# Top-k indexed attention block followed by a gated state-space block

A Trainium2 kernel in Tile, and a series of changes to it. Each change is traced through the code, then its result is given.

The kernel walks a flat list `units`, each with four matmul steps, and computes every projection as three F32R products of high and low parts. Weights arrive by DMA into three `raw` buffers, those of the first five tiles into `T` tiles, and are split by the Scalar and Vector engines `LEAD = 3` units ahead into `T` tiles. Matmul results land in eight PSUM `banks` of tag `s` and are drained by `evac` generators. Generators started with `spawn` are advanced by `step_threads`, so norms, indexing, attention heads and state-space steps are traced between matmul units. The schedule is manual: instructions keep the traced order on each engine, and semaphores come from the tracked reads and writes of each tile.

## The inputs

The reference program's inputs, by name, type and shape:

~~~text
x: float32 [1, 512, 2048]
norm_w: float32 [2, 2048]
a_w_in: float32 [1, 2048, 9296]
a_w_out: float32 [1, 2048, 2048]
rel_bias: float32 [32, 16]
b_w_in: float32 [1, 2048, 10304]
b_conv_w: float32 [1, 4, 6144]
b_conv_b: float32 [1, 6144]
b_dt_bias: float32 [1, 64]
b_a_log: float32 [1, 64]
b_d: float32 [1, 64]
b_norm_w: float32 [1, 4096]
b_w_out: float32 [1, 4096, 2048]
final_norm_w: float32 [2048]
~~~

## The kernel

This version passes the check below.

~~~python
import math
from contextlib import ExitStack
import numpy as np
import concourse.bass as bass
import concourse.tile as tile
from concourse import mybir
from concourse._compat import with_exitstack
F32 = mybir.dt.float32
F32R = mybir.dt.float32r
AF = mybir.ActivationFunctionType
ALU = mybir.AluOpType
AX = mybir.AxisListType.X
P = 128
S = 512
D = 2048
KD = D // P
NB = S // P
HA = 16
HI = 64
TOPK = 128
EPS = 1e-6
INNER = 4096
KI = INNER // P
HB = 64
G = 8
STATE = 128
LEAD = 3
HOP = 2
WARM = 12
NEG = -1e30
FILL = -1e37
GONE = -3e38
C_NW0, C_NW1, C_FW, C_BNW, C_CW, C_CB, C_D = 0, 16, 32, 48, 80, 272, 320
NCOLS = 352
@with_exitstack
def kernel_body(
    ctx: ExitStack,
    tc: tile.TileContext,
    xT: bass.AP,
    wa: bass.AP,
    wav: bass.AP,
    wai: bass.AP,
    wao: bass.AP,
    wb: bass.AP,
    wbd: bass.AP,
    wbo: bass.AP,
    cols_in: bass.AP,
    heads_in: bass.AP,
    rel_in: bass.AP,
    onehot_in: bass.AP,
    outT: bass.AP,
):
    nc = tc.nc
    ve, sc, te, gp, sy = nc.vector, nc.scalar, nc.tensor, nc.gpsimd, nc.sync
    const = ctx.enter_context(tc.tile_pool(name="const", bufs=1))
    raw_pool = ctx.enter_context(tc.tile_pool(name="raw", bufs=3))
    slots = ctx.enter_context(tc.tile_pool(name="slots", bufs=86))
    small = ctx.enter_context(tc.tile_pool(name="small", bufs=24))
    banks = ctx.enter_context(tc.tile_pool(name="banks", bufs=8, space=bass.MemoryType.PSUM))
    dram = ctx.enter_context(tc.tile_pool(name="dram", bufs=1, space=bass.MemoryType.DRAM))
    ctx.enter_context(tc.manual_schedule())
    def T(name, dt=F32):
        return slots.tile([P, S], dt, tag="u", name=name)
    def SM(name, n=4):
        return small.tile([P, 4], F32, tag="sm", name=name)[:, :n]
    def PS(name):
        return banks.tile([P, S], F32, tag="s", name=name)
    def f(ap):
        return ap.bitcast(F32)
    def mul(out, a, b):
        ve.tensor_tensor(out=out, in0=a, in1=b, op=ALU.mult)
    def add(out, a, b):
        ve.tensor_tensor(out=out, in0=a, in1=b, op=ALU.add)
    def sub(out, a, b):
        ve.tensor_tensor(out=out, in0=a, in1=b, op=ALU.subtract)
    def split(hi, lo, src):
        sc.copy(out=hi, in_=src)
        yield HOP
        sub(lo, src, f(hi))
    def split_scaled(name, src, col):
        hi, lo = T(name + "h", F32R), T(name + "l", F32R)
        sc.activation(out=hi, in_=src, func=AF.Copy, scale=col)
        yield HOP
        ve.scalar_tensor_tensor(out=lo, in0=src, scalar=col, in1=f(hi), op0=ALU.mult, op1=ALU.subtract)
        return hi, lo
    ones = const.tile([P, P], F32, name="ones")
    ve.memset(ones, 1.0)
    warm = PS("warm")
    for _ in range(WARM):
        te.matmul(warm[:, :P], ones, ones, start=True, stop=True)
    cols = const.tile([P, NCOLS], F32, name="cols")
    heads = const.tile([HB, 2], F32, name="heads")
    sy.dma_start(out=cols, in_=cols_in)
    ve.tensor_scalar(out=cols[:, C_CW:C_D], in0=cols[:, C_CW:C_D], scalar1=0.5, scalar2=None, op0=ALU.mult)
    def col(base, k):
        return cols[:, base + k : base + k + 1]
    ident = const.tile([P, P], F32, name="ident")
    tri = const.tile([P, P], F32, name="tri")
    cmax = const.tile([P, P], F32, name="cmax")
    m0 = const.tile([P, P], F32, name="m0")
    ve.memset(cmax, 3e38)
    ve.memset(m0, 0.0)
    gp.affine_select(out=ident, in_=ones, pattern=[[1, P]], compare_op=ALU.is_equal, fill=0.0,
                     base=0, channel_multiplier=-1)
    gp.affine_select(out=tri, in_=ones, pattern=[[1, P]], compare_op=ALU.is_ge, fill=0.0,
                     base=0, channel_multiplier=-1)
    gp.affine_select(out=cmax, in_=cmax, pattern=[[-1, P]], compare_op=ALU.is_ge, fill=FILL,
                     base=0, channel_multiplier=1)
    gp.affine_select(out=m0, in_=m0, pattern=[[-1, P]], compare_op=ALU.is_ge, fill=NEG,
                     base=0, channel_multiplier=1)
    rbc = const.tile([P, S], F32, name="rbc")
    rcol = const.tile([P, 4], F32, name="rcol")
    qscale = const.tile([P, 4], F32, name="qscale")
    iwc = const.tile([P, NB, HA], F32, name="iwc")
    dt_tok = const.tile([P, NB, HB], F32, name="dt_tok")
    aloc = const.tile([P, NB, HB], F32, name="aloc")
    dtd = const.tile([P, 2, HB], F32, name="dtd")
    negA = const.tile([HB, 1], F32, name="negA")
    threads = []
    now = [0]
    def spawn(gen, delay=1):
        threads.append([now[0] + delay, gen])
    def run(gen):
        if gen is not None:
            spawn(gen, 0)
            step_threads()
    def step_threads():
        for th in list(threads):
            while th[0] <= now[0]:
                try:
                    th[0] = now[0] + max(next(th[1]) or 1, 1)
                except StopIteration:
                    threads.remove(th)
                    break
    class Dense:
        def __init__(self, src, ncol, nk, operand, evac, t0=0, t1=S, packed=False, early=None,
                     order=None, keep=(), given=None):
            self.order = list(order or range(nk // 4))
            self.keep, self.given = keep, given
            self.src, self.ncol, self.nk, self.operand, self.evac = src, ncol, nk, operand, evac
            self.t0, self.t1, self.packed, self.early = t0, t1, packed, early
            self.raw = {}
            self.w = {}
        def load(self, c, eng=sy):
            r = raw_pool.tile([P, 16 * P], F32, tag="raw", name="raw")
            src = self.src if self.nk == 16 else self.src[c]
            eng.dma_start(out=r[:, : 16 * self.ncol], in_=src.rearrange("p k j -> p (k j)"))
            n = 4 * self.ncol
            for u in range(4):
                self.raw[4 * c + u] = r[:, u * n : (u + 1) * n]
        def load_unit(self, u, eng):
            r = T("rawu")
            eng.dma_start(out=r, in_=self.src[:, 4 * u : 4 * u + 4].rearrange("p k j -> p (k j)"))
            self.raw[u] = r
        def split_hi(self, u):
            n = 4 * self.ncol
            if self.given and u in self.given.keep:
                return
            if self.packed:
                w = T("wp", F32R).rearrange("p (k j) -> p k j", k=4)
                self.w[u] = [w[:, :, : self.ncol], w[:, :, self.ncol : 2 * self.ncol], w[:, :, : 2 * self.ncol]]
            else:
                self.w[u] = [T(nm, F32R)[:, :n].rearrange("p (k j) -> p k j", k=4) for nm in ("wh", "wl")]
            sc.copy(out=self.w[u][0], in_=self.raw[u].rearrange("p (k j) -> p k j", k=4))
        def split_lo(self, u):
            if self.given and u in self.given.keep:
                return
            hi, lo = self.w[u][:2]
            sub(lo, self.raw.pop(u).rearrange("p (k j) -> p k j", k=4), f(hi))
        def mm(self, u, kk):
            first = u == self.order[0] and kk == 0
            if first:
                self.acc = PS("acc")
            ts, m = slice(self.t0, self.t1), self.ncol
            out = self.acc[:, : self.t1 - self.t0]
            held = self.given.w if self.given and u in self.given.keep else self.w
            w = [a[:, kk] for a in held[u]]
            k = 4 * u + kk
            xh, xl = self.operand(k)
            last = u == self.order[-1] and kk == 3
            if self.packed:
                te.matmul(out[: 2 * m], w[2], xh[:, ts], start=first, stop=last, skip_group_check=True)
                te.matmul(out[:m], w[0], xl[:, ts], start=False, stop=last, skip_group_check=True)
            else:
                te.matmul(out[:m], w[0], xh[:, ts], start=first, stop=False)
                te.matmul(out[:m], w[0], xl[:, ts], start=False, stop=False)
                te.matmul(out[:m], w[1], xh[:, ts], start=False, stop=last)
            if kk == 3 and u not in self.keep:
                del held[u]
            if last:
                run(self.evac(out if self.packed else out[:m]))
    class TokenMajor:
        given, early = None, None
        def __init__(self, src, operand, evac):
            self.src, self.operand, self.evac, self.nk = src, operand, evac, 64
            self.raw, self.w = {}, {}
        def load(self, c, eng=sy):
            r = raw_pool.tile([P, 16 * P], F32, tag="raw", name="raw")
            eng.dma_start(out=r, in_=self.src[c].rearrange("p k j -> p (k j)"))
            for u in range(4):
                self.raw[4 * c + u] = r[:, u * S : (u + 1) * S]
        def split_hi(self, u):
            self.w[u] = [T("wh", F32R), T("wl", F32R)]
            sc.copy(out=self.w[u][0], in_=self.raw[u])
        def split_lo(self, u):
            sub(self.w[u][1], self.raw.pop(u), f(self.w[u][0]))
        def mm(self, u, b):
            if u == 0 and b == 0:
                self.acc = [PS("acc") for _ in range(NB)]
            wh, wl = self.w[u]
            xh, xl = self.operand(u)
            bs, out = slice(b * P, (b + 1) * P), self.acc[b]
            te.matmul(out, xh[:, bs], wh, start=u == 0, stop=False)
            te.matmul(out, xh[:, bs], wl, start=False, stop=False)
            te.matmul(out, xl[:, bs], wh, start=False, stop=u == 15)
            if b == NB - 1:
                del self.w[u]
            if u == 15:
                run(self.evac(out, b))
    tiles = []
    units = []
    hooks = {}
    def dense(src, ncol, nk, operand, evac, **kw):
        d = Dense(src, ncol, nk, operand, evac, **kw)
        tiles.append(d)
        if d.early is None:
            for u in d.order:
                units.append((d, u))
        return d
    def at_unit(idx, fn):
        hooks.setdefault(idx, []).append(fn)
    def rms_chain(acc, count, want_cols, done):
        ss = PS("ss")
        for b in range(NB):
            te.matmul(ss[:, b : b + 1], acc[:, b * P : (b + 1) * P], ones[:, 0:1], start=True, stop=True)
        r = yield from rsqrt_cols(ss[:, :4], count)
        yield 4
        bc = PS("bc")
        for b in range(NB):
            te.matmul(bc[:, b * P : (b + 1) * P], r[:, b : b + 1].to_broadcast([P, P]), ident,
                      start=True, stop=True)
        ve.tensor_copy(out=rbc, in_=bc)
        if want_cols:
            ve.tensor_copy(out=rcol, in_=r)
        if done:
            done()
    def rsqrt_cols(ss, count):
        n = ss.shape[1]
        v, r, t = SM("v", n), SM("r", n), SM("t", n)
        ve.tensor_scalar(out=v, in0=ss, scalar1=1.0 / count, scalar2=EPS, op0=ALU.mult, op1=ALU.add)
        sc.activation(out=t, in_=v, func=AF.Sqrt)
        yield HOP
        ve.reciprocal(out=r, in_=t)
        mul(t, v, r)
        mul(t, t, r)
        ve.tensor_scalar(out=t, in0=t, scalar1=-0.5, scalar2=1.5, op0=ALU.mult, op1=ALU.add)
        mul(r, r, t)
        return r
    class SquareSum:
        def __init__(self):
            self.acc = None
        def push(self, x):
            q = T("sq")
            sc.activation(out=q, in_=x, func=AF.Square)
            yield HOP
            if self.acc is None:
                self.acc = q
            else:
                add(self.acc, self.acc, q)
    xf, xhl = {}, {}
    def load_x(k, eng):
        xf[k] = T("x")
        eng.dma_start(out=xf[k], in_=xT[k])
    def prep_x(k):
        xhl[k] = yield from split_scaled("x", xf[k], col(C_NW0, k))
    opA = lambda k: xhl[k]
    sum0 = SquareSum()
    def square_x():
        for k in range(KD):
            yield from sum0.push(xf.pop(k))
            yield 1
        yield 4
        yield from rms_chain(sum0.acc, D, True, after_rms0)
    def after_rms0():
        ve.tensor_scalar(out=qscale, in0=rcol, scalar1=P ** -0.5, scalar2=None, op0=ALU.mult)
    bias_scr = dram.tile([HA, P * 385], F32, name="bias_scr")
    def bias_setup():
        rel, oh = T("rel"), T("oh")
        sy.dma_start(out=rel[:32, :HA], in_=rel_in)
        sy.dma_start(out=oh[:32, :384], in_=onehot_in)
        yield 16
        r = PS("r")
        te.matmul(r[:HA, :384], rel[:32, :HA], oh[:32, :384], start=True, stop=True)
        rs, c0 = T("rs"), SM("c0", 1)
        ve.tensor_copy(out=c0[:HA], in_=r[:HA, 0:1])
        ve.tensor_scalar(out=rs[:HA, :384], in0=r[:HA, :384], scalar1=c0[:HA], scalar2=None, op0=ALU.subtract)
        dst = bias_scr.rearrange("h (p m) -> h p m", m=385)[:, :, 0:384]
        sy.dma_start(out=dst, in_=rs[:HA, None, :384].to_broadcast([HA, P, 384]))
    def bias_load(h):
        b = T("bias")
        src = bias_scr[h : h + 1, 127 : 127 + P * 384]
        src = src.rearrange("o (p m) -> (o p) m", m=384)[:, 0:256]
        sy.dma_start(out=b[:, :256], in_=src)
        return b[:, :256]
    iqhl = {}
    ikhl = []
    score = {}
    sel = {}
    def evac_iq(t):
        def go(ps):
            a, b = T("iqa", F32R), T("iqb", F32R)
            for q, h, l in ((a, slice(0, HI), slice(HI, P)), (b, slice(HI, P), slice(0, HI))):
                sc.copy(out=q[h, :384], in_=ps[h])
                yield HOP
                sub(q[l, :384], ps[h], f(q[h, :384]))
            iqhl[t] = (a, b)
        return go
    def evac_idx(ps):
        ik, iw = T("ik"), T("iw")
        mul(ik[:HI], ps[:HI], rbc[:HI])
        mul(iw[HI : HI + HA], ps[HI : HI + HA], rbc[HI : HI + HA])
        hi, lo = T("ikh", F32R), T("ikl", F32R)
        yield 1
        yield from split(hi[:HI], lo[:HI], ik[:HI])
        sy.dma_start(out=f(hi[HI:]), in_=f(hi[:HI]))
        sy.dma_start(out=f(lo[HI:]), in_=f(lo[:HI]))
        ikhl.extend([hi, lo])
        spawn(index_thread(iw), 14)
    def index_thread(iw):
        pt = PS("iwt")
        for b in range(NB):
            te.transpose(pt[:, b * HA : (b + 1) * HA], iw[HI : HI + HA, b * P : (b + 1) * P],
                         ident[HI : HI + HA, HI : HI + HA])
        ve.tensor_tensor(out=iwc, in0=pt[:, : NB * HA].rearrange("p (b h) -> p b h", h=HA),
                         in1=rcol[:, :, None].to_broadcast([P, NB, HA]), op=ALU.mult)
        ve.tensor_scalar(out=iwc, in0=iwc, scalar1=(HA * HI) ** -0.5, scalar2=None, op0=ALU.mult)
        yield 1
        hi, lo = ikhl
        for i in range(1, NB):
            w = (i + 1) * P
            s = T("score")
            score[i] = s
            for h in range(HA):
                q = iqhl[h // 2][h % 2]
                r = slice((h % 2) * HI, (h % 2 + 1) * HI)
                qs = slice((i - 1) * P, i * P)
                ps = PS("dots")
                te.matmul(ps[:, :w], q[:, qs], hi[:, :w], start=True, stop=False)
                te.matmul(ps[:, :w], q[r, qs], lo[r, :w], start=False, stop=True)
                rl = T("relu")
                yield 1
                sc.activation(out=rl[:, :w], in_=ps[:, :w], func=AF.Relu)
                yield HOP
                if h == 0:
                    ve.tensor_scalar(out=s[:, :w], in0=rl[:, :w], scalar1=iwc[:, i, h : h + 1], scalar2=None,
                                     op0=ALU.mult)
                else:
                    ve.scalar_tensor_tensor(out=s[:, :w], in0=rl[:, :w], scalar=iwc[:, i, h : h + 1],
                                            in1=s[:, :w], op0=ALU.mult, op1=ALU.add)
            dg = s[:, i * P : w]
            ve.tensor_tensor(out=dg, in0=dg, in1=cmax, op=ALU.min)
            spawn(topk_thread(i, w))
        iqhl.clear()
        ikhl.clear()
    def topk_thread(i, w):
        s = score.pop(i)
        for r in range(TOPK // 8):
            m8 = small.tile([P, 8], F32, tag="m8", name="m8")
            ve.max(out=m8, in_=s[:, :w])
            ve.match_replace(out=s[:, :w], in_to_replace=m8, in_values=s[:, :w], imm_value=GONE)
            yield i + 1
        ve.tensor_scalar(out=s[:, :w], in0=s[:, :w], scalar1=-2e38, scalar2=NEG, op0=ALU.is_gt, op1=ALU.mult)
        sel[i] = s
    silu_g, o_wait, og, oghl = {}, {}, {}, {}
    qhl, khl, vhl, bias_t = {}, {}, {}, {}
    def silu_from(ps, out):
        zr, t = T("zr"), T("th")
        ve.scalar_tensor_tensor(out=zr, in0=ps, scalar=0.5, in1=rbc, op0=ALU.mult, op1=ALU.mult)
        yield 1
        sc.activation(out=t, in_=zr, func=AF.Tanh)
        yield HOP
        ve.scalar_tensor_tensor(out=out, in0=t, scalar=1.0, in1=zr, op0=ALU.add, op1=ALU.mult)
    def evac_g(h):
        def go(ps):
            s = T("silug")
            yield from silu_from(ps, s)
            if h in o_wait:
                o = o_wait.pop(h)
                mul(o, o, s)
                og[h] = o
            else:
                silu_g[h] = s
        return go
    def evac_q(h):
        def go(ps):
            hi, lo = T("qh", F32R), T("ql", F32R)
            bias_t[h] = bias_load(h)
            yield from split(hi, lo, ps)
            qhl[h] = (hi, lo)
        return go
    def evac_k(h):
        def go(ps):
            kf, hi, lo = T("kf"), T("kh", F32R), T("kl", F32R)
            mul(kf, ps, rbc)
            yield 1
            yield from split(hi, lo, kf)
            khl[h] = (hi, lo)
            spawn(head_thread(h), 3)
        return go
    def evac_v(grp):
        def go(ps, b):
            hi, lo = T("vh", F32R), T("vl", F32R)
            vhl[grp, b] = (hi, lo)
            sc.activation(out=hi, in_=ps, func=AF.Copy, scale=rcol[:, b : b + 1])
            yield HOP
            ve.scalar_tensor_tensor(out=lo, in0=ps, scalar=rcol[:, b : b + 1], in1=f(hi), op0=ALU.mult,
                                    op1=ALU.subtract)
        return go
    def head_thread(h):
        qh, ql = qhl.pop(h)
        kh, kl = khl.pop(h)
        bias = bias_t.pop(h)
        la, lb, lc = T("la"), T("lb"), T("lc")
        prob = {3: la, 0: lb[:, :P], 2: lb[:, P:], 1: lc[:, : 2 * P]}
        for grp in ((3,), (2, 0), (1,)):
            ps = PS("sps")
            for i in grp:
                w = (i + 1) * P
                o = ps[:, P:] if i == 2 else ps[:, :w]
                qs = slice(i * P, w)
                te.matmul(o, qh[:, qs], kh[:, :w], start=True, stop=False)
                te.matmul(o, qh[:, qs], kl[:, :w], start=False, stop=False)
                te.matmul(o, ql[:, qs], kh[:, :w], start=False, stop=True)
            yield 2
            for i in grp:
                w = (i + 1) * P
                o = ps[:, P:] if i == 2 else ps[:, :w]
                l = prob[i]
                nm, sm = SM("nm", 1), SM("sm", 1)
                ve.scalar_tensor_tensor(out=l[:, :w], in0=o, scalar=qscale[:, i : i + 1],
                                        in1=(sel[i][:, :w] if i else m0), op0=ALU.mult, op1=ALU.add)
                if i:
                    add(l[:, w - 2 * P : w], l[:, w - 2 * P : w], bias)
                else:
                    add(l[:, :P], l[:, :P], bias[:, P:])
                yield 1
                ve.tensor_reduce(out=nm, in_=l[:, :w], op=ALU.max, axis=AX, negate=True)
                yield 1
                sc.activation(out=l[:, :w], in_=l[:, :w], func=AF.Exp, bias=nm, accum_out=sm)
                yield HOP
                ve.reciprocal(out=sm, in_=sm)
                ve.tensor_scalar(out=l[:, :w], in0=l[:, :w], scalar1=sm, scalar2=None, op0=ALU.mult)
            yield 1
        yield 2
        pt = {}
        for grp in ((0,), (1, 3), (2,)):
            ps = PS("ptp")
            n = 0
            hi, lo = T("pth", F32R), T("ptl", F32R)
            for j in grp:
                for i in range(j, NB):
                    te.transpose(ps[:, n + (i - j) * P : n + (i - j + 1) * P],
                                 prob[i][:, j * P : (j + 1) * P], ident)
                w = (NB - j) * P
                pt[j] = (hi[:, n : n + w], lo[:, n : n + w])
                n += w
            yield 2
            yield from split(hi[:, :n], lo[:, :n], ps[:, :n])
            yield 1
        yield 3
        o = PS("av")
        for j in range(NB):
            hs = slice((h % 4) * P, (h % 4 + 1) * P)
            vh, vl = vhl[h // 4, j]
            ph, pl = pt[j]
            te.matmul(o[:, j * P :], vh[:, hs], ph, start=j == 0, stop=False, skip_group_check=True)
            te.matmul(o[:, j * P :], vh[:, hs], pl, start=False, stop=False, skip_group_check=True)
            te.matmul(o[:, j * P :], vl[:, hs], ph, start=False, stop=j == NB - 1, skip_group_check=True)
            if h % 4 == 3:
                del vhl[h // 4, j]
        res = T("og")
        yield 2
        if h in silu_g:
            mul(res, o, silu_g.pop(h))
            og[h] = res
        else:
            sc.copy(out=res, in_=o)
            o_wait[h] = res
    def og_convert_thread():
        for h in range(HA):
            while h not in og:
                yield 1
            x = og.pop(h)
            hi, lo = T("ogh", F32R), T("ogl", F32R)
            yield from split(hi, lo, x)
            oghl[h] = (hi, lo)
        sel.clear()
    x1_scr = dram.tile([KD, P, S], F32, name="x1_scr")
    xres, x1hl = {}, {}
    sum1 = SquareSum()
    def res_load(src, j):
        xres[j] = T("xres")
        sy.dma_start(out=xres[j], in_=src[j])
    def evac_oa(j):
        def go(ps):
            x1 = xres.pop(j)
            add(x1, x1, ps)
            sy.dma_start(out=x1_scr[j], in_=x1)
            if j + 2 < KD:
                res_load(xT, j + 2)
            if j < KD - 1:
                yield 1
            x1hl[j] = yield from split_scaled("x1", x1, col(C_NW1, j))
            yield from sum1.push(x1)
            if j == KD - 1:
                oghl.clear()
                spawn(rms_chain(sum1.acc, D, False, None), 8)
        return go
    r_scr = dram.tile([HB, 768], F32, name="r_scr")
    dt_ready = [False]
    def evac_dt(ps):
        H = slice(0, HB)
        v, v2 = T("dtv")[H], T("dtl")[H]
        sc.copy(out=v2, in_=ps[HB:])
        yield HOP
        add(v, v2, ps[H])
        mul(v, v, rbc[H])
        yield 2
        ve.tensor_scalar(out=v, in0=v, scalar1=heads[:, 0:1], scalar2=None, op0=ALU.add)
        a, u, z, w, pz = T("a")[H], T("uu")[H], T("z")[H], T("w")[H], T("pz")[H]
        yield 1
        sc.activation(out=a, in_=v, func=AF.Abs)
        yield 1
        sc.activation(out=u, in_=a, func=AF.Exp, scale=-1.0)
        yield HOP
        ve.tensor_scalar(out=z, in0=u, scalar1=2.0, scalar2=None, op0=ALU.add)
        for c in range(2 * NB):
            yield 2
            ve.reciprocal(out=w[:, c * 64 : (c + 1) * 64], in_=z[:, c * 64 : (c + 1) * 64])
        yield 2
        mul(z, u, w)
        mul(w, z, z)
        yield 2
        ve.tensor_scalar(out=pz, in0=w, scalar1=1.0 / 15, scalar2=1.0 / 13, op0=ALU.mult, op1=ALU.add)
        for c in (11, 9, 7, 5, 3, 1):
            mul(pz, pz, w)
            ve.tensor_scalar(out=pz, in0=pz, scalar1=1.0 / c, scalar2=None, op0=ALU.add)
            yield 3
        mul(pz, pz, z)
        ve.tensor_scalar(out=v, in0=v, scalar1=0.0, scalar2=None, op0=ALU.max)
        yield 3
        dt = T("dt")[H]
        ve.scalar_tensor_tensor(out=dt, in0=pz, scalar=2.0, in1=v, op0=ALU.mult, op1=ALU.add)
        sc.activation(out=negA, in_=heads[:, 1:2], func=AF.Exp)
        yield HOP
        ve.tensor_scalar(out=negA, in0=negA, scalar1=-1.0, scalar2=None, op0=ALU.mult)
        ad, one = a, u
        ve.tensor_scalar(out=ad, in0=dt, scalar1=negA, scalar2=None, op0=ALU.mult)
        ve.memset(one, 1.0)
        yield 3
        scans = []
        for c in range(NB):
            t = T("scan")[H]
            n = S - c * P
            ve.tensor_tensor_scan(out=t[:, :n], data0=one[:, :n], data1=ad[:, c * P :], initial=0.0,
                                  op0=ALU.mult, op1=ALU.add)
            scans.append(t)
            yield 2
        r0, r1, r2, r3 = scans
        for o, src in ((0, r0[:, : 2 * P]), (256, r2[:, : 2 * P]), (512, r1[:, :P]), (640, r3[:, :P])):
            sy.dma_start(out=r_scr[:, o : o + src.shape[1]], in_=src)
        yield 8
        pt = PS("dtp")
        for c in range(NB):
            te.transpose(pt[:, c * HB : (c + 1) * HB], dt[:, c * P : (c + 1) * P], ident[H, H])
            te.transpose(pt[:, 256 + c * HB : 256 + (c + 1) * HB], scans[c][:, :P], ident[H, H])
        yield 2
        ve.tensor_copy(out=dt_tok, in_=pt[:, :256].rearrange("p (c h) -> p c h", h=HB))
        ve.tensor_copy(out=aloc, in_=pt[:, 256:].rearrange("p (c h) -> p c h", h=HB))
        end = PS("end")
        for c, last in ((0, 2 * P - 1), (1, P - 1)):
            te.matmul(end[:, c * HB : (c + 1) * HB], scans[c][:, last : last + 1].to_broadcast([HB, P]), ident[H, H],
                      start=True, stop=True)
        yield 2
        ve.tensor_tensor(out=dtd, in0=end[:, : 2 * HB].rearrange("p (c h) -> p c h", h=HB), in1=aloc[:, :2],
                         op=ALU.subtract)
        yield 1
        sc.activation(out=dtd, in_=dtd, func=AF.Exp)
        yield HOP
        ve.tensor_tensor(out=dtd, in0=dtd, in1=dt_tok[:, :2], op=ALU.mult)
        dt_ready[0] = True
    opB = lambda k: x1hl[k]
    bhl, chl, cbt, state_in, xs, xdt, yoff, decay, bcl = {}, {}, {}, {}, {}, {}, {}, {}, {}
    zs, yy, yg, yghl = {}, {}, {}, {}
    def conv_silu(ps, ct, out):
        rw, hh = T("rw"), T("hh")
        mul(rw, ps, rbc)
        yield 1
        sc.activation(out=hh, in_=rw, func=AF.Identity, scale=col(C_CW, 4 * ct + 3), bias=col(C_CB, ct))
        yield HOP
        for d in (1, 2, 3):
            ve.scalar_tensor_tensor(out=hh[:, d:], in0=rw[:, : S - d], scalar=col(C_CW, 4 * ct + 3 - d),
                                    in1=hh[:, d:], op0=ALU.mult, op1=ALU.add)
            yield 1
        t = rw
        sc.activation(out=t, in_=hh, func=AF.Tanh)
        yield HOP
        ve.scalar_tensor_tensor(out=out, in0=t, scalar=1.0, in1=hh, op0=ALU.add, op1=ALU.mult)
    def evac_bc(g, which):
        def go(ps):
            v = T("bcv")
            yield from conv_silu(ps, (KI if which is bhl else KI + G) + g, v)
            hi, lo = T("bch", F32R), T("bcl", F32R)
            yield 1
            yield from split(hi, lo, v)
            which[g] = (hi, lo, v)
            if which is chl:
                spawn(cb_thread(g), 11)
        return go
    def cb_thread(g):
        bh, bl, bv = bhl.pop(g)
        ch, cl, _ = chl.pop(g)
        cba, cbb = T("cba"), T("cbb")
        pa, pb = PS("cpa"), PS("cpb")
        for s, pp in ((0, pa[:, :256]), (2, pa[:, 256:]), (1, pb[:, :P]), (3, pb[:, P:256])):
            ss = slice(s * P, (s + 1) * P)
            ls = slice(s * P, (s // 2 + 1) * 256)
            te.matmul(pp, bh[:, ss], ch[:, ls], start=True, stop=False)
            te.matmul(pp, bh[:, ss], cl[:, ls], start=False, stop=False)
            te.matmul(pp, bl[:, ss], ch[:, ls], start=False, stop=True)
            if s == 2:
                yield 1
        for s in range(2):
            te.transpose(pb[:, 256 + s * P : 256 + (s + 1) * P], bv[:, s * P : (s + 1) * P], ident)
        yield 2
        cut = lambda a: a.rearrange("p (e l) -> p e l", l=P)
        tri2 = tri[:, None, :].to_broadcast([P, 2, P])
        ve.tensor_tensor(out=cut(cba)[:, 0:4:2], in0=cut(pa)[:, 0:4:2], in1=tri2, op=ALU.mult)
        sc.copy(out=cut(cba)[:, 1:4:2], in_=cut(pa)[:, 1:4:2])
        yield 1
        ve.tensor_tensor(out=cut(cbb)[:, :2], in0=cut(pb)[:, :2], in1=tri2, op=ALU.mult)
        bth, btl = T("bth", F32R)[:, :256], T("btl", F32R)[:, :256]
        yield from split(bth, btl, pb[:, 256:])
        cbt[g] = [cba[:, :256], cba[:, 256:], cbb[:, :256]]
        state_in[g] = (bth, btl, ch, cl)
    def evac_x(p):
        def go(ps):
            v = T("xs")
            yield from conv_silu(ps, p, v)
            xs[p] = v
        return go
    def evac_z(p):
        def go(ps):
            v = T("zs")
            yield from silu_from(ps, v)
            zs[p] = v
            yield from try_yg(p)
        return go
    yg_scr = dram.tile([KI, P, S], F32, name="yg_scr")
    sum2 = SquareSum()
    SPILL = 24
    def try_yg(p):
        if p in zs and p in yy:
            y = yy.pop(p)
            mul(y, y, zs.pop(p))
            if p < SPILL:
                sy.dma_start(out=yg_scr[p], in_=y)
                yg[p] = None
            else:
                yg[p] = y
            yield 1
            yield from sum2.push(y)
    def bc_load(p):
        ts = []
        for m in range(3):
            t = T("bc")
            src = r_scr[2 * p : 2 * p + 2, 256 * m : 256 * (m + 1)]
            sy.dma_start(out=t.rearrange("p (e l) -> p e l", e=2), in_=src[None].to_broadcast([P, 2, 256]))
            ts.append(t)
        bcl[p] = ts
    heads2 = lambda a: a.rearrange("p (c e d) -> p c e d", e=2, d=64)
    def xdt_make(p, d2):
        ps = PS("xst")
        for c in range(NB):
            te.transpose(ps[:, c * P : (c + 1) * P], xs[p][:, c * P : (c + 1) * P], ident)
        v = T("xdt")
        hs = slice(2 * p, 2 * p + 2)
        yield 2
        ve.tensor_tensor(out=heads2(v), in0=heads2(ps), in1=dt_tok[:, :, hs, None].to_broadcast([P, NB, 2, 64]),
                         op=ALU.mult)
        ve.tensor_tensor(out=heads2(d2), in0=heads2(ps[:, :256]),
                         in1=dtd[:, :, hs, None].to_broadcast([P, 2, 2, 64]), op=ALU.mult)
        yield 1
        st = [T("xdhl", F32R) for _ in range(2)]
        part = lambda e, lo: st[e].rearrange("p (c h d) -> p c h d", h=2, d=64)[:, :, lo ^ e]
        for e in range(2):
            sc.copy(out=part(e, 0), in_=heads2(v)[:, :, e])
        yield HOP
        for e in range(2):
            sub(part(e, 1), heads2(v)[:, :, e], f(part(e, 0)))
        xdt[p] = st
    def pairs_thread(p):
        bth, btl, ch, cl = state_in[p // 4]
        d2 = T("xd2")
        for e in range(2):
            yield from xdt_make(p + e, d2[:, 256 * e : 256 * e + 256])
        hi, lo = T("xd2h", F32R), T("xd2l", F32R)
        yield from split(hi, lo, d2)
        yield 8
        st = PS("st")[:, :256]
        blk = lambda a, s: a.rearrange("p (e c d) -> p c e d", e=2, c=2)[:, s]
        for s in range(2):
            ss = slice(s * P, (s + 1) * P)
            te.matmul(st, bth[:, ss], blk(hi, s), start=s == 0, stop=False)
            te.matmul(st, bth[:, ss], blk(lo, s), start=False, stop=False)
            te.matmul(st, btl[:, ss], blk(hi, s), start=False, stop=s == 1)
        sh, sl = T("sth", F32R)[:, :256], T("stl", F32R)[:, :256]
        yield 2
        yield from split(sh, sl, st)
        yield 5
        yo = PS("yo")
        for e in range(2):
            o, es = yo[:, 256 * e : 256 * e + 256], slice(e * P, (e + 1) * P)
            te.matmul(o, sh[:, es], ch[:, 256:], start=True, stop=False)
            te.matmul(o, sh[:, es], cl[:, 256:], start=False, stop=False)
            te.matmul(o, sl[:, es], ch[:, 256:], start=False, stop=True)
        t = T("yo")
        yield 2
        sc.copy(out=t, in_=yo)
        for e in range(2):
            yoff[p + e] = t[:, 256 * e : 256 * e + 256]
    BLOCK = (0, 2, None)
    def m_make(p, m):
        t = bcl[p][m]
        t3 = t.rearrange("p (e l) -> p e l", e=2)
        cb = cbt[p // 4][m]
        if m == 1:
            ex = T("ex")[:, :256]
            for e in range(2):
                r = slice(64 * e, 64 * e + 64)
                sc.activation(out=ex[r], in_=t3[r, e], func=AF.Exp)
            decay[p] = ex
            yield 1
        for e in range(2):
            parts = ((0, 256, BLOCK[m]),) if m < 2 else ((0, P, 1), (P, 256, 3))
            for a, b, s in parts:
                sc.activation(out=t3[:, e, a:b], in_=t3[:, e, a:b], func=AF.Relu, scale=-1.0,
                              bias=aloc[:, s, 2 * p + e : 2 * p + e + 1])
            yield 1
        sc.activation(out=t, in_=t, func=AF.Exp, scale=-1.0)
        yield HOP
        ve.tensor_tensor(out=t3, in0=t3, in1=cb[:, None, :].to_broadcast([P, 2, 256]), op=ALU.mult)
        hi, lo = T("mh", F32R), T("ml", F32R)
        yield 1
        yield from split(hi, lo, t)
        yield 8
        while m_next[0] != (p, m):
            yield 1
        yield from m_mul(p, m, hi, lo)
    yps = {}
    m_next = [(0, 0)]
    def m_mul(p, m, hi, lo):
        m_next[0] = (p, m + 1) if m < 2 else (p + 1, 0)
        if m == 0:
            yps[p] = (PS("y0"), PS("y1"))
        ys = yps[p]
        if m < 2:
            todo = [(BLOCK[m], 256 * m, 0, 256, m == 0, False)]
        else:
            todo = [(1, P, 0, P, False, False), (3, 256 + P, P, P, False, True)]
        for s, o, a, n, first, last in todo:
            for e in range(2):
                x = xdt[p][e][:, s * P : (s + 1) * P]
                out = ys[e][:, o : o + n]
                te.matmul(out, x, hi[:, 256 * e + a : 256 * e + a + n], start=first, stop=False,
                          skip_group_check=True)
                te.matmul(out, x, lo[:, 256 * e + a : 256 * e + a + n], start=False, stop=last,
                          skip_group_check=True)
        if m == 2:
            v = T("yy")
            while p not in yoff:
                yield 1
            x = xs.pop(p)
            del yps[p]
            late = slice(256, 512)
            t = yoff.pop(p)
            mul(t, t, decay.pop(p))
            yield 2
            for e in range(2):
                r, q = slice(64 * e, 64 * e + 64), slice(64 - 64 * e, 128 - 64 * e)
                ve.scalar_tensor_tensor(out=v[r], in0=x[r], scalar=col(C_D, p)[r], in1=ys[e][r],
                                        op0=ALU.mult, op1=ALU.add)
                yield 1
                add(v[r], v[r], ys[e][q])
                yield 1
            add(v[:, late], v[:, late], t)
            yield 1
            yy[p] = v
            xdt.pop(p)
            bcl.pop(p)
            yield from try_yg(p)
    PACE = 11
    def ssd_thread():
        while not dt_ready[0]:
            yield 1
        bc_load(0)
        due = 0
        for p in range(KI):
            if p % 2 == 0 and p not in started:
                while p + 1 not in xs or p // 4 not in state_in:
                    yield 1
                started.add(p)
                spawn(pairs_thread(p), 0)
            if p + 1 < KI:
                bc_load(p + 1)
            while p not in xdt:
                yield 1
            for m in range(3):
                while now[0] < due:
                    yield 1
                due = now[0] + PACE
                spawn(m_make(p, m), 0)
                if p % 2 == 1 and m == 0 and p + 2 in xs and p + 1 < KI and (p + 1) // 4 in state_in:
                    started.add(p + 1)
                    spawn(pairs_thread(p + 1), 0)
            if p % 4 == 3 and p // 4 > 0:
                cbt.pop(p // 4 - 1)
                state_in.pop(p // 4 - 1)
    started = set()
    opO = lambda k: yghl[k]
    ygr = {}
    def yg_reload(p):
        if yg[p] is None:
            ygr[p] = T("ygr")
            sy.dma_start(out=ygr[p], in_=yg_scr[p])
        else:
            ygr[p] = yg[p]
    def yg_convert(p):
        yghl[p] = yield from split_scaled("yg", ygr.pop(p), col(C_BNW, p))
    x2 = {}
    sum3 = SquareSum()
    def residual_ob(t, ps, j, ts):
        mul(t, ps, rbc[:, ts])
        add(t, t, xres[j][:, ts])
    def evac_ob(j):
        def go(ps):
            t = PS("x2p") if j >= KD - 5 else T("x2")
            residual_ob(t, ps, j, slice(0, S))
            del xres[j]
            if j + 2 < KD:
                res_load(x1_scr, j + 2)
            yield 1
            yield from sum3.push(t)
            sc.activation(out=t, in_=t, func=AF.Copy, scale=col(C_FW, j))
            x2[j] = t
        return go
    def evac_last(half):
        def go(ps):
            j = KD - 1
            ts = slice(256 * half, 256 * half + 256)
            if half == 0:
                x2[j] = T("x2")
            t = x2[j][:, ts]
            residual_ob(t, ps, j, ts)
            q = T("sq")[:, :256]
            sc.activation(out=q, in_=t, func=AF.Square)
            sc.activation(out=t, in_=t, func=AF.Copy, scale=col(C_FW, j))
            yield HOP if half else 6
            ss = PS("ss")
            for b in range(2):
                c = slice(ts.start + b * P, ts.start + (b + 1) * P)
                te.matmul(ss[:, b : b + 1], sum3.acc[:, c], ones[:, 0:1], start=True, stop=False)
                te.matmul(ss[:, b : b + 1], q[:, b * P : (b + 1) * P], ones[:, 0:1], start=False, stop=True)
            r = yield from rsqrt_cols(ss[:, :2], D)
            yield 1 if half else 6
            bc = PS("bc")
            for b in range(2):
                te.matmul(bc[:, b * P : (b + 1) * P], r[:, b : b + 1].to_broadcast([P, P]), ident,
                          start=True, stop=True)
            rf = T("rf")[:, :256]
            sc.copy(out=rf, in_=bc[:, :256])
            yield 1
            for j in range(0, KD, 2):
                o = T("out")
                for e in range(2):
                    mul(o[:, 256 * e : 256 * e + 256], x2[j + e][:, ts], rf)
                sy.dma_start(out=outT[j : j + 2, :, ts].rearrange("j p l -> p j l"),
                             in_=o.rearrange("p (j l) -> p j l", j=2))
                yield 2
        return go
    def mark():
        return len(units)
    EARLY_TILES = 5
    for t in range(8):
        dense(wa[t], P, 16, opA, evac_iq(t), t0=P, early=t if t < EARLY_TILES else None)
        if t == EARLY_TILES - 1:
            for u in range(4):
                for d in tiles:
                    units.append((d, u))
    dense(wai, 80, 16, opA, evac_idx)
    for h in range(12):
        dense(wa[8 + h], P, 16, opA, evac_g(h))
    for h in range(HA):
        if h % 4 == 0:
            d = TokenMajor(wav[h // 4], opA, evac_v(h // 4))
            tiles.append(d)
            for u in range(16):
                units.append((d, u))
        dense(wa[24 + 2 * h], P, 16, opA, evac_q(h))
        dense(wa[25 + 2 * h], P, 16, opA, evac_k(h))
    u_fill_a = mark()
    for h in range(12, HA):
        dense(wa[8 + h], P, 16, opA, evac_g(h))
    u_out_a = mark()
    for j in range(KD):
        dense(wao[j], P, 16, lambda k: oghl[k], evac_oa(j))
    u_b = mark()
    dense(wbd, HB, 16, opB, evac_dt, packed=True)
    zi = 0
    for g in range(G):
        dense(wb[KI + KI + g], P, 16, opB, evac_bc(g, bhl))
        dense(wb[KI + KI + G + g], P, 16, opB, evac_bc(g, chl))
        for q in range(4):
            dense(wb[KI + 4 * g + q], P, 16, opB, evac_x(4 * g + q))
        for _ in range(3):
            dense(wb[zi], P, 16, opB, evac_z(zi))
            zi += 1
    u_fill_b = mark()
    while zi < KI:
        dense(wb[zi], P, 16, opB, evac_z(zi))
        zi += 1
    u_out_b = mark()
    for j in range(KD - 1):
        dense(wbo[j], P, 32, opO, evac_ob(j))
    first_half = dense(wbo[KD - 1], P, 32, opO, evac_last(0), t1=256, keep=(4, 5, 6, 7))
    dense(wbo[KD - 1], P, 32, opO, evac_last(1), t0=256, order=range(7, -1, -1), given=first_half)
    u_end = mark()
    at_unit(40, lambda: spawn(bias_setup(), 0))
    at_unit(17, lambda: spawn(square_x(), 0))
    at_unit(u_fill_a, lambda: spawn(og_convert_thread(), 0))
    at_unit(u_out_a - 2, lambda: [res_load(xT, j) for j in range(2)])
    at_unit(u_b - 4, lambda: sy.dma_start(out=heads, in_=heads_in))
    at_unit(u_b, lambda: spawn(ssd_thread(), 1))
    EARLY = 18
    def convert_thread():
        for p in range(3):
            yg_reload(p)
        nxt = 3
        yield 1
        for p in range(KI):
            while p >= EARLY and now[0] < 4 * (u_out_b - 3):
                yield 1
            while p not in yg:
                yield 1
            while nxt < KI and nxt in yg and nxt <= p + 3:
                yg_reload(nxt)
                nxt += 1
            spawn(yg_convert(p), 0)
            if p < EARLY:
                yield 4
            else:
                yield 1
    at_unit(u_out_b - 24, lambda: spawn(convert_thread(), 0))
    at_unit(u_out_b + 5, lambda: spawn(rms_chain(sum2.acc, INNER, False, x1hl.clear), 0))
    at_unit(u_out_b + 1, lambda: [res_load(x1_scr, j) for j in range(2)])
    chunks = [(d, c) for d in tiles if d.early is None for c in range(1 if d.given else d.nk // 16)]
    nxt_chunk = [0]
    def load_next(eng=sy):
        if nxt_chunk[0] < len(chunks):
            d, c = chunks[nxt_chunk[0]]
            d.load(c, eng)
            nxt_chunk[0] += 1
    early = tiles[:EARLY_TILES]
    def load_early(u, eng):
        early[0].load_unit(u, eng)
        for k in range(4 * u, 4 * u + 4):
            load_x(k, eng)
            yield 1
        for d in early[1:]:
            d.load_unit(u, eng)
            yield 1
    def load_early_thread():
        for u in range(1, 4):
            yield from load_early(u, sc)
            yield 3
        load_next(sc)
        yield 8
        load_next(sc)
        yield 16
        load_next(sc)
    for _ in load_early(0, sy):
        pass
    def prep_x_thread():
        for k in range(4, KD):
            spawn(prep_x(k), 0)
            yield 3
    def split_now(i):
        d, u = units[i]
        d.split_hi(u)
        d.split_lo(u)
    split_now(0)
    for k in range(4):
        for _ in prep_x(k):
            pass
    for i in range(1, LEAD):
        split_now(i)
    spawn(load_early_thread(), 0)
    spawn(prep_x_thread(), 3)
    for i in range(u_end):
        j = i + LEAD
        for kk in range(4):
            now[0] = 4 * i + kk
            if j < u_end and kk == 0:
                units[j][0].split_hi(units[j][1])
            if j < u_end and kk == 2:
                units[j][0].split_lo(units[j][1])
                if units[j][1] % 4 == 3 and units[j][0].early is None and not units[j][0].given:
                    load_next()
            if kk == 0:
                for fn in hooks.get(i, []):
                    fn()
            step_threads()
            units[i][0].mm(units[i][1], kk)
    now[0] += 1
    while threads:
        step_threads()
        now[0] += 1
def _rel_onehot():
    n = np.maximum(255 - np.arange(384), 0)
    nf = np.maximum(n, 1).astype(np.float32)
    large = 16 + (np.log(nf / np.float32(16)) / np.float32(math.log(8.0)) * np.float32(16)).astype(np.int32)
    bucket = np.where(n < 16, n, np.minimum(large, 31))
    return (bucket[None, :] == np.arange(32)[:, None]).astype(np.float32)
def _tiled(w):
    k, n = w.shape
    return np.ascontiguousarray(w.reshape(k // P, P, n // P, P).transpose(2, 1, 0, 3))
def _cols(v):
    return np.ascontiguousarray(v.reshape(-1, P).T)
def kernel(**inputs):
    import numpy as _np
    import concourse.bacc as _bacc
    import concourse.tile as _tile
    from concourse import mybir as _mybir
    from concourse.bass_utils import run_bass_kernel_spmd as _run
    v = {k: _np.asarray(a) for k, a in inputs.items()}
    a = v["a_w_in"][0]
    w = HA * P
    qk = _np.stack([a[:, i * w : (i + 1) * w].reshape(D, HA, P) for i in range(2)], axis=2)
    main = _np.concatenate([a[:, 4 * w : 4 * w + 1024], a[:, 3 * w : 4 * w], qk.reshape(D, 2 * w)], axis=1)
    wv = a[:, 2 * w : 3 * w].reshape(4, 4, P, 4, S)
    idx = a[:, 4 * w + 1024 :]
    b = v["b_w_in"][0]
    nb = INNER + INNER + 2 * G * STATE
    conv_w = v["b_conv_w"][0].reshape(4, 48, P).transpose(2, 1, 0).reshape(P, 192)
    dexp = _np.repeat(v["b_d"][0], 64)
    arrays = {
        "xT": _np.ascontiguousarray(v["x"][0].T).reshape(KD, P, S),
        "wa": _tiled(main),
        "wav": _np.ascontiguousarray(wv.transpose(3, 0, 2, 1, 4)),
        "wai": _np.ascontiguousarray(idx.reshape(KD, P, 80).transpose(1, 0, 2)),
        "wao": _tiled(v["a_w_out"][0]),
        "wb": _tiled(b[:, :nb]),
        "wbd": _np.ascontiguousarray(b[:, nb:].reshape(KD, P, HB).transpose(1, 0, 2)),
        "wbo": _np.ascontiguousarray(
            v["b_w_out"][0].reshape(2, KD, P, KD, P).transpose(3, 0, 2, 1, 4)),
        "cols": _np.ascontiguousarray(_np.concatenate(
            [_cols(v["norm_w"][0]), _cols(v["norm_w"][1]), _cols(v["final_norm_w"]), _cols(v["b_norm_w"][0]),
             conv_w, _cols(v["b_conv_b"][0]), _cols(dexp)], axis=1)),
        "heads": _np.ascontiguousarray(_np.stack([v["b_dt_bias"][0], v["b_a_log"][0]], axis=1)),
        "rel": _np.ascontiguousarray(v["rel_bias"]),
        "onehot": _rel_onehot(),
    }
    nc = _bacc.Bacc("TRN2", target_bir_lowering=False, num_devices=1)
    args = [nc.dram_tensor(n, x.shape, _mybir.dt.from_np(x.dtype), kind="ExternalInput").ap()
            for n, x in arrays.items()]
    args.append(nc.dram_tensor("out_0_dram", (KD, P, S), F32, kind="ExternalOutput").ap())
    with _tile.TileContext(nc) as tc:
        kernel_body(tc, *args)
    r = _run(nc, [arrays], core_ids=[0])
    out = r.results[0]["out_0_dram"].reshape(D, S)
    return _np.ascontiguousarray(out.T).reshape(1, S, D)
~~~

## The check

Each version is built for the chip and then run in the instruction-level simulator with its race detector on. The run must end, and the outputs must be finite and agree with the reference within bounds. A version can fail by a data race (a PSUM bank conflict among them), a semaphore race, a deadlock, NaN or inf, wrong values, a read of memory that it has not written, or a refusal by the build. The simulator fills memory that was never written with NaN and refuses most reads of bytes that still belong to an earlier tile. Tile gives a tile its slot at its first write; tiles of one tag take their slots in the order in which the code first writes them, while other ready work may be reordered; a deadlock over slots is found when the kernel is built.

## Change 1, to the kernel above

This one passes the check and is taken as given; a later change starts from it.

~~~diff
--- before.py
+++ after.py
@@ -113,7 +113,7 @@
     qscale = const.tile([P, 4], F32, name="qscale")
     iwc = const.tile([P, NB, HA], F32, name="iwc")
     dt_tok = const.tile([P, NB, HB], F32, name="dt_tok")
-    aloc = const.tile([P, NB, HB], F32, name="aloc")
+    naloc = const.tile([P, NB, HB], F32, name="naloc")
     dtd = const.tile([P, 2, HB], F32, name="dtd")
     negA = const.tile([HB, 1], F32, name="negA")
     threads = []
@@ -576,14 +576,14 @@
             te.transpose(pt[:, 256 + c * HB : 256 + (c + 1) * HB], scans[c][:, :P], ident[H, H])
         yield 2
         ve.tensor_copy(out=dt_tok, in_=pt[:, :256].rearrange("p (c h) -> p c h", h=HB))
-        ve.tensor_copy(out=aloc, in_=pt[:, 256:].rearrange("p (c h) -> p c h", h=HB))
+        ve.tensor_scalar(out=naloc, in0=pt[:, 256:].rearrange("p (c h) -> p c h", h=HB), scalar1=-1.0, scalar2=None,
+                         op0=ALU.mult)
         end = PS("end")
         for c, last in ((0, 2 * P - 1), (1, P - 1)):
             te.matmul(end[:, c * HB : (c + 1) * HB], scans[c][:, last : last + 1].to_broadcast([HB, P]), ident[H, H],
                       start=True, stop=True)
         yield 2
-        ve.tensor_tensor(out=dtd, in0=end[:, : 2 * HB].rearrange("p (c h) -> p c h", h=HB), in1=aloc[:, :2],
-                         op=ALU.subtract)
+        ve.tensor_tensor(out=dtd, in0=end[:, : 2 * HB].rearrange("p (c h) -> p c h", h=HB), in1=naloc[:, :2], op=ALU.add)
         yield 1
         sc.activation(out=dtd, in_=dtd, func=AF.Exp)
         yield HOP
@@ -683,7 +683,7 @@
         ps = PS("xst")
         for c in range(NB):
             te.transpose(ps[:, c * P : (c + 1) * P], xs[p][:, c * P : (c + 1) * P], ident)
-        v = T("xdt")
+        v, hi, lo = T("xdt"), T("xdh", F32R), T("xdl", F32R)
         hs = slice(2 * p, 2 * p + 2)
         yield 2
         ve.tensor_tensor(out=heads2(v), in0=heads2(ps), in1=dt_tok[:, :, hs, None].to_broadcast([P, NB, 2, 64]),
@@ -744,10 +744,10 @@
         for e in range(2):
             parts = ((0, 256, BLOCK[m]),) if m < 2 else ((0, P, 1), (P, 256, 3))
             for a, b, s in parts:
-                sc.activation(out=t3[:, e, a:b], in_=t3[:, e, a:b], func=AF.Relu, scale=-1.0,
-                              bias=aloc[:, s, 2 * p + e : 2 * p + e + 1])
-            yield 1
-        sc.activation(out=t, in_=t, func=AF.Exp, scale=-1.0)
+                ve.tensor_scalar(out=t3[:, e, a:b], in0=t3[:, e, a:b], scalar1=naloc[:, s, 2 * p + e : 2 * p + e + 1],
+                                 scalar2=0.0, op0=ALU.add, op1=ALU.min)
+        yield 1
+        sc.activation(out=t, in_=t, func=AF.Exp)
         yield HOP
         ve.tensor_tensor(out=t3, in0=t3, in1=cb[:, None, :].to_broadcast([P, 2, 256]), op=ALU.mult)
         hi, lo = T("mh", F32R), T("ml", F32R)
@@ -762,39 +762,38 @@
     def m_mul(p, m, hi, lo):
         m_next[0] = (p, m + 1) if m < 2 else (p + 1, 0)
         if m == 0:
-            yps[p] = (PS("y0"), PS("y1"))
-        ys = yps[p]
+            yps[p] = (PS("yx"), PS("yl"))
+        yx, yl = yps[p]
+        xh, xl = xdt[p]
+        two = lambda a: a.rearrange("p (e l) -> p e l", e=2)
         if m < 2:
-            todo = [(BLOCK[m], 256 * m, 0, 256, m == 0, False)]
+            todo = [(BLOCK[m], yl if m else yx, hi, lo, True, False)]
         else:
-            todo = [(1, P, 0, P, False, False), (3, 256 + P, P, P, False, True)]
-        for s, o, a, n, first, last in todo:
-            for e in range(2):
-                x = xdt[p][e][:, s * P : (s + 1) * P]
-                out = ys[e][:, o : o + n]
-                te.matmul(out, x, hi[:, 256 * e + a : 256 * e + a + n], start=first, stop=False,
-                          skip_group_check=True)
-                te.matmul(out, x, lo[:, 256 * e + a : 256 * e + a + n], start=False, stop=last,
-                          skip_group_check=True)
+            todo = [(1, two(yx)[:, :, P:], two(hi)[:, :, :P], two(lo)[:, :, :P], False, True),
+                    (3, two(yl)[:, :, P:], two(hi)[:, :, P:], two(lo)[:, :, P:], False, True)]
+        for s, out, mh, ml, first, last in todo:
+            ss = slice(s * P, (s + 1) * P)
+            te.matmul(out, xh[:, ss], mh, start=first, stop=False, skip_group_check=True)
+            te.matmul(out, xh[:, ss], ml, start=False, stop=False, skip_group_check=True)
+            te.matmul(out, xl[:, ss], mh, start=False, stop=last, skip_group_check=True)
         if m == 2:
             v = T("yy")
             while p not in yoff:
                 yield 1
+            yield 2
             x = xs.pop(p)
             del yps[p]
             late = slice(256, 512)
-            t = yoff.pop(p)
-            mul(t, t, decay.pop(p))
-            yield 2
+            mul(v[:, late], yoff.pop(p), decay.pop(p))
+            ve.scalar_tensor_tensor(out=v[:, late], in0=x[:, late], scalar=col(C_D, p), in1=v[:, late],
+                                    op0=ALU.mult, op1=ALU.add)
+            yield 1
             for e in range(2):
-                r, q = slice(64 * e, 64 * e + 64), slice(64 - 64 * e, 128 - 64 * e)
-                ve.scalar_tensor_tensor(out=v[r], in0=x[r], scalar=col(C_D, p)[r], in1=ys[e][r],
+                r, es = slice(64 * e, 64 * e + 64), slice(256 * e, 256 * e + 256)
+                ve.scalar_tensor_tensor(out=v[r, :256], in0=x[r, :256], scalar=col(C_D, p)[r], in1=yx[r, es],
                                         op0=ALU.mult, op1=ALU.add)
-                yield 1
-                add(v[r], v[r], ys[e][q])
-                yield 1
-            add(v[:, late], v[:, late], t)
-            yield 1
+                add(v[r, late], v[r, late], yl[r, es])
+                yield 1
             yy[p] = v
             xdt.pop(p)
             bcl.pop(p)
~~~

## Change 2, on top of change 1

~~~diff
--- before.py
+++ after.py
@@ -691,14 +691,8 @@
         ve.tensor_tensor(out=heads2(d2), in0=heads2(ps[:, :256]),
                          in1=dtd[:, :, hs, None].to_broadcast([P, 2, 2, 64]), op=ALU.mult)
         yield 1
-        st = [T("xdhl", F32R) for _ in range(2)]
-        part = lambda e, lo: st[e].rearrange("p (c h d) -> p c h d", h=2, d=64)[:, :, lo ^ e]
-        for e in range(2):
-            sc.copy(out=part(e, 0), in_=heads2(v)[:, :, e])
-        yield HOP
-        for e in range(2):
-            sub(part(e, 1), heads2(v)[:, :, e], f(part(e, 0)))
-        xdt[p] = st
+        yield from split(hi, lo, v)
+        xdt[p] = (hi, lo)
     def pairs_thread(p):
         bth, btl, ch, cl = state_in[p // 4]
         d2 = T("xd2")
@@ -780,7 +774,6 @@
             v = T("yy")
             while p not in yoff:
                 yield 1
-            yield 2
             x = xs.pop(p)
             del yps[p]
             late = slice(256, 512)
~~~

The change makes `xdt_make` split `v` into the whole tiles `hi` and `lo`, stores that pair in `xdt[p]`, and drops a two-step yield in `m_mul`. Two things are to be checked: whether `xdt[p]` has the order and column layout that `m_mul` and its `yx` and `yl` reads expect, and whether `yoff[p]` and `decay[p]` are written before `m_mul` multiplies them without that yield.

`v` is filled through `heads2(v)`, so column `128*c + 64*e + d` holds chunk `c`, head `e`. `split(hi, lo, v)` copies all 512 columns into `hi` and then writes `lo` as `v` minus `f(hi)`. The stored pair has the order that `xh, xl = xdt[p]` unpacks. `xh[:, ss]` takes the 128 columns of chunk `s`, so head `e` lands on output rows from `64*e`, and the columns of `mh` from `256*e` are head `e`. `yx[r, es]` and `yl[r, es]` read exactly these diagonal blocks. Two F32R tiles are written per `p`, the number the version it starts from put in `st`.

`pairs_thread` sets `xdt[p]` after 5 steps and `yoff[p]` after 31, with no waiting loop. `m_make` starts after `xdt[p]`, is paced by 11 and takes 14 steps to `m_mul`, so `m = 2` comes at step 41 or later. The loop on `yoff` also guards it. `decay[p] = ex` precedes the `m_mul` of `m = 1`, which alone sets `m_next` to `(p, 2)`. Both tiles are written earlier in the trace, and the tracked dependency orders the `mul` behind them.

Verdict: it passes the check.

Result: the version passed the check.

## Change 3, to the kernel above

~~~diff
--- before.py
+++ after.py
@@ -878,15 +878,19 @@
                 te.matmul(bc[:, b * P : (b + 1) * P], r[:, b : b + 1].to_broadcast([P, P]), ident,
                           start=True, stop=True)
             rf = T("rf")[:, :256]
-            sc.copy(out=rf, in_=bc[:, :256])
-            yield 1
+            if not half:
+                sc.copy(out=rf, in_=bc[:, :256])
+                yield 1
             for j in range(0, KD, 2):
                 o = T("out")
                 for e in range(2):
-                    mul(o[:, 256 * e : 256 * e + 256], x2[j + e][:, ts], rf)
+                    mul(o[:, 256 * e : 256 * e + 256], x2[j + e][:, ts],
+                        bc[:, :256] if half and j + e < KD - 5 else rf)
+                if half and j == 0:
+                    sc.copy(out=rf, in_=bc[:, :256])
                 sy.dma_start(out=outT[j : j + 2, :, ts].rearrange("j p l -> p j l"),
                              in_=o.rearrange("p (j l) -> p j l", j=2))
-                yield 2
+                yield 1 if half else 2
         return go
     def mark():
         return len(units)
~~~

The change lets the second half of `evac_last` multiply most output tiles by `bc` directly, copies `rf` after the first pair, and shortens the yield. Two things are to be checked: whether every `mul` has at most one PSUM input given where each `x2` tile lives, and whether `rf` is written before the first `mul` of the second half that reads it.

`evac_ob` puts `t` in `PS("x2p")` for `j >= KD - 5`, which is 11 to 14; `x2[0]` to `x2[10]` and `x2[15]` come from `T("x2")` in SBUF. In the second half the other operand is `bc[:, :256]` when `j + e < 11` and `rf`, an SBUF tile, from 11 up. So indices 0 to 10 pair SBUF with PSUM, 11 to 14 pair PSUM with SBUF, and 15 reads SBUF twice. The Trainium skill, page "PSUM — Partial Sum Buffer", allows a VectorE instruction one PSUM tensor input, and no `mul` has two. The first half still uses `rf` throughout.

`sc.copy(out=rf, in_=bc[:, :256])` runs at `j == 0`, after the products for `x2[0]` and `x2[1]`. The first `mul` on `rf` has `j = 10`, `e = 1`, five pairs later, and the tracked write orders it behind the copy. The ScalarE copy and the VectorE products that read `bc` use one bank, and same-bank accesses of two engines to one tile are serialized. `bc` is now held to index 10. Beside it stand four `x2p`, and at most the last `acc` and `ss`: seven of eight banks. No further PSUM tile is written after `bc`, so nothing waits on its slot.

Verdict: it passes the check.

Result: the version passed the check.

## Change 4, on top of change 2

~~~diff
--- before.py
+++ after.py
@@ -319,12 +319,14 @@
         ik, iw = T("ik"), T("iw")
         mul(ik[:HI], ps[:HI], rbc[:HI])
         mul(iw[HI : HI + HA], ps[HI : HI + HA], rbc[HI : HI + HA])
-        hi, lo = T("ikh", F32R), T("ikl", F32R)
-        yield 1
-        yield from split(hi[:HI], lo[:HI], ik[:HI])
+        hi, la, lb = T("ikh", F32R), T("ikla", F32R), T("iklb", F32R)
+        ve.memset(f(la[HI:]), 0.0)
+        ve.memset(f(lb[:HI]), 0.0)
+        yield 1
+        yield from split(hi[:HI], la[:HI], ik[:HI])
         sy.dma_start(out=f(hi[HI:]), in_=f(hi[:HI]))
-        sy.dma_start(out=f(lo[HI:]), in_=f(lo[:HI]))
-        ikhl.extend([hi, lo])
+        sy.dma_start(out=f(lb[HI:]), in_=f(la[:HI]))
+        ikhl.extend([hi, la, lb])
         spawn(index_thread(iw), 14)
     def index_thread(iw):
         pt = PS("iwt")
@@ -335,18 +337,17 @@
                          in1=rcol[:, :, None].to_broadcast([P, NB, HA]), op=ALU.mult)
         ve.tensor_scalar(out=iwc, in0=iwc, scalar1=(HA * HI) ** -0.5, scalar2=None, op0=ALU.mult)
         yield 1
-        hi, lo = ikhl
+        hi, *los = ikhl
         for i in range(1, NB):
             w = (i + 1) * P
             s = T("score")
             score[i] = s
             for h in range(HA):
                 q = iqhl[h // 2][h % 2]
-                r = slice((h % 2) * HI, (h % 2 + 1) * HI)
                 qs = slice((i - 1) * P, i * P)
                 ps = PS("dots")
                 te.matmul(ps[:, :w], q[:, qs], hi[:, :w], start=True, stop=False)
-                te.matmul(ps[:, :w], q[r, qs], lo[r, :w], start=False, stop=True)
+                te.matmul(ps[:, :w], q[:, qs], los[h % 2][:, :w], start=False, stop=True)
                 rl = T("relu")
                 yield 1
                 sc.activation(out=rl[:, :w], in_=ps[:, :w], func=AF.Relu)
@@ -774,6 +775,7 @@
             v = T("yy")
             while p not in yoff:
                 yield 1
+            yield 2
             x = xs.pop(p)
             del yps[p]
             late = slice(256, 512)
~~~

The change replaces the index key's `lo` by zero-padded `la` and `lb`, uses all partitions in its second matmul, and adds a yield in `m_mul`. Two things are to be checked: whether halves zeroed by `memset` through `f` are valid F32R matmul operands, and whether `los[h % 2]` holds the low part exactly on the rows where `q` holds its high part, with zeros elsewhere.

`ve.memset(f(la[HI:]), 0.0)` and `ve.memset(f(lb[:HI]), 0.0)` write fp32 zero words over 64 partitions and 512 columns. Zero needs no rounding, so the same word is an exact F32R zero, and the kernel already fills `hi[HI:]` through `f` by DMA. The other halves come from `split` for `la[:HI]` and from a DMA for `lb[HI:]`. Both are traced before `index_thread`, so all 128 rows are written.

`evac_iq` gives `a` its high part on rows 0 to 63 and its low part on 64 to 127; `b` is the reverse. `iqhl[h // 2][h % 2]` picks `a` for even `h`, and `los` is `[la, lb]`. `la` has the key's low part on rows 0 to 63, `lb` on 64 to 127, so the high query rows meet it, and the finite low rows meet zero. `qs` stays within the 384 written columns. The third tile takes one more slot of tag `u` until `ikhl.clear()` near unit 76; 32 tiles of `xhl`, 16 of `iqhl`, 8 of weights, 10 of `silu_g`, 3 scores, these 3 and a handful of temporaries stay below 86.

In `m_mul` the added `yield 2` precedes the pops of `xs`, `yoff` and `decay`, keyed by `p`. The next `yx` and `yl` follow at least 11 steps after the matmuls, and this pair's last read is at 4.

Verdict: it passes the check.

Result: the version passed the check.

## Change 5, to the kernel above

~~~diff
--- before.py
+++ after.py
@@ -26,7 +26,7 @@
 STATE = 128
 LEAD = 3
 HOP = 2
-WARM = 12
+WARM = 14
 NEG = -1e30
 FILL = -1e37
 GONE = -3e38
@@ -56,7 +56,7 @@
     raw_pool = ctx.enter_context(tc.tile_pool(name="raw", bufs=3))
     slots = ctx.enter_context(tc.tile_pool(name="slots", bufs=86))
     small = ctx.enter_context(tc.tile_pool(name="small", bufs=24))
-    banks = ctx.enter_context(tc.tile_pool(name="banks", bufs=8, space=bass.MemoryType.PSUM))
+    banks = ctx.enter_context(tc.tile_pool(name="banks", bufs=4, space=bass.MemoryType.PSUM))
     dram = ctx.enter_context(tc.tile_pool(name="dram", bufs=1, space=bass.MemoryType.DRAM))
     ctx.enter_context(tc.manual_schedule())
     def T(name, dt=F32):
~~~

The change raises `WARM` from 12 to 14 and lowers the PSUM pool `banks` from eight buffers to four. Two things are to be checked: whether the four `acc` tiles of `TokenMajor` can get slots together with the other tiles of tag `s` live then, and whether `evac_last` can get its `ss` and `bc` while the `x2p` tiles of `evac_ob` are held.

`TokenMajor` opens four `acc` tiles at `u == 0` and drains them at `u == 15`; `head_thread(3)` then wants a fifth bank for `sps`. `evac_ob` keeps four `x2p` for `j` 11 to 14, and `evac_last` adds an `acc`, `ss` and `bc`. Both exceed four slots, but they lie at unit 84 and beyond, and the same shortage comes earlier.

`EARLY_TILES = 5` and `units` is filled with `u` outside and `d` inside. Units 0 to 3 each take a `PS("acc")`, and unit 4 needs a fifth. One of these slots frees only after `evac_iq` reads the first tile, whose last matmul is in unit 15. The schedule is manual, so the matmuls keep the traced order on TensorE, and unit 15 waits behind unit 4. Unit 4 waits for the slot that unit 15 would free.

The loads jam too. Three `raw` buffers hold the chunks of tiles 5 to 7. Their `split_hi` copies stand on ScalarE's FIFO behind the `sc.copy` with which `evac_iq(0)` reads the first accumulator, so a fourth load gets no buffer. `WARM` only adds two matmuls into `warm`.

Verdict: it deadlocks.

Result: the version deadlocked.

~~~text
DeadlockException: Deadlock detected!
Tile acc_289 (needed by I-290, InstMatmult from kernel.py::185) is waiting for a slot of tag 's' of pool 'banks' (bufs=4); all of that tag's slots are held by acc_174, acc_202, acc_229, acc_257.
Tile raw_653 (needed by I-654, InstDMACopy from kernel.py::147) is waiting for a slot of tag 'raw' (without tag= or offset=, a tile's tag is its name) of pool 'raw' (bufs=3); all of that tag's slots are held by raw_399, raw_442, raw_508.
If the tiles on a line above must be live at the same time, raise bufs= for their tag or give some of them another tag.
  line 1077, in kernel: with _tile.TileContext(nc) as tc:
~~~
